# A change to a kernel

A Trainium2 kernel in raw Bass. Each change is traced through the code before it is run; then its result is given, and at the end why.

## The inputs

From the reference program:

~~~python
D_MODEL = 1024
BATCH = 1
SEQ = 256
DEPTH = 2
NORM_EPS = 1e-6
D_FF = 2816
FFN_RES_SCALE = 0.5
CONV_K = 4
SSD_HEADS = 16
SSD_HEAD_DIM = 64
SSD_WIDTH = SSD_HEADS * SSD_HEAD_DIM
SSD_GROUPS = 2
SSD_STATE = 128
SSD_CHUNK = 128
SSD_XBC = SSD_WIDTH + 2 * SSD_GROUPS * SSD_STATE
LRU_WIDTH = 1024
LRU_BLOCKS = 16
LRU_BLOCK_DIM = LRU_WIDTH // LRU_BLOCKS
LRU_C = 8.0
HYB_IN = SSD_WIDTH + SSD_XBC + SSD_HEADS + LRU_WIDTH + LRU_WIDTH
HYB_SPLITS = (SSD_WIDTH,
              SSD_WIDTH + SSD_XBC,
              SSD_WIDTH + SSD_XBC + SSD_HEADS,
              SSD_WIDTH + SSD_XBC + SSD_HEADS + LRU_WIDTH)
HYB_OUT = SSD_WIDTH + LRU_WIDTH
DIFF_HEADS = 8
DIFF_HEAD_DIM = 64
DIFF_WIDTH = DIFF_HEADS * 2 * DIFF_HEAD_DIM
Q_BLOCK = 128
ROPE_THETA = 500000.0
ROT_DIM = DIFF_HEAD_DIM // 4
N_EVEN = (DEPTH + 1) // 2
N_ODD = DEPTH // 2
kernel_name = "hybrid_ssd_rglru_diffattn_macaron"
~~~

The reference program's inputs, by name, type and shape:

~~~text
x: float32 [1, 256, 1024]
norm_ff1: float32 [2, 1024]
ffn1_gate: float32 [2, 1024, 2816]
ffn1_up: float32 [2, 1024, 2816]
ffn1_down: float32 [2, 2816, 1024]
norm_mix: float32 [2, 1024]
norm_ff2: float32 [2, 1024]
ffn2_gate: float32 [2, 1024, 2816]
ffn2_up: float32 [2, 1024, 2816]
ffn2_down: float32 [2, 2816, 1024]
hyb_w_in: float32 [1, 1024, 4624]
ssd_conv_w: float32 [1, 4, 1536]
ssd_conv_b: float32 [1, 1536]
ssd_dt_bias: float32 [1, 16]
ssd_a_log: float32 [1, 16]
ssd_d: float32 [1, 16]
ssd_norm: float32 [1, 1024]
lru_conv_w: float32 [1, 4, 1024]
lru_conv_b: float32 [1, 1024]
lru_w_ra: float32 [1, 16, 64, 64]
lru_b_ra: float32 [1, 1024]
lru_w_ix: float32 [1, 16, 64, 64]
lru_b_ix: float32 [1, 1024]
lru_lambda: float32 [1, 1024]
hyb_w_out: float32 [1, 2048, 1024]
dif_w_qkv: float32 [1, 1024, 3072]
dif_lq1: float32 [1, 64]
dif_lk1: float32 [1, 64]
dif_lq2: float32 [1, 64]
dif_lk2: float32 [1, 64]
dif_subln: float32 [1, 128]
dif_w_o: float32 [1, 1024, 1024]
final_norm: float32 [1024]
~~~

## The kernel

This version passes the check below. Parts that the changes do not touch are left out, as marked.

~~~python
import math
from contextlib import ExitStack
import numpy as np
import concourse.bass as bass
from concourse import mybir
P = 128
D, T, FF = 1024, 256, 2816
DT, FT = D // P, FF // P
TC = T // P
F32, F32R, BF16 = mybir.dt.float32, mybir.dt.float32r, mybir.dt.bfloat16
ALU, ACT, AX = mybir.AluOpType, mybir.ActivationFunctionType, mybir.AxisListType.X
EPS = 1e-6
RING = 4
# ... lines 14 to 18 left out
HEADS, HD = 16, 64
# ... lines 20 to 46 left out
def trunk(nc, a, out, phases=PHASES):
    ctx = ExitStack()
    with ctx:
# ... lines 50 to 53 left out
        raw = sb("raw", [P, RING, SLOT])
        whi = sb("whi", [P, RING, SLOT], F32R)
        wlo = sb("wlo", [P, RING, SLOT], F32R)
        h = sb("h", [P, DT, T])
        xn = sb("xn", [P, DT, 2, T], F32R)
        hid = sb("hid", [P, FT, 2, T], F32R)
# ... lines 60 to 70 left out
        psum = ctx.enter_context(nc.psum_tensor("psum", [P, 8, 512], F32))
        banks = [psum[:, i, :] for i in range(8)]
# ... lines 73 to 82 left out
        s_raw = [sem(f"s_raw{i}") for i in range(RING)]
        s_whi = sem("s_whi")
        s_wlo = sem("s_wlo")
        s_blk = sem("s_blk")
        s_h = sem("s_h")
# ... lines 88 to 91 left out
        s_acc = sem("s_acc")
# ... lines 93 to 113 left out
        s_out = sem("s_out")
        first = [0]
        for kind, _ in phases:
            first.append(first[-1] + PAIRS[kind])
        def hidden_before(n):
            return FT * sum(1 for kind, _ in phases[:n] if kind == "ffn")
        gu = arena[:, 0:1024].rearrange("p (b g t) -> p b g t", b=2, g=2)
        act_g = arena[:, 1024:1536].rearrange("p (b t) -> p b t", b=2)
        hu = arena[:, 1536:2048].rearrange("p (b t) -> p b t", b=2)
        cor = arena[:, 2048:3072].rearrange("p (b g t) -> p b g t", b=2, g=2)
        fin = arena[:, 4096:4096 + DT * T].rearrange("p (d t) -> p d t", d=DT)
        rb2 = rb[:].unsqueeze(1).to_broadcast([P, 2, T])
        def tile_of(buf, s, k):
            return buf[:, s, 0:k * P].rearrange("p (k m) -> p k m", k=k)
        def load(sp, b, s, src, k, ring_full=True):
            if ring_full and not (isinstance(b, int) and b < RING):
                sp.wait_ge(s_wlo, b - RING + 1)
            sp.dma_start(tile_of(raw, s, k), src).then_inc(s_raw[s], 16)
        def load_x(sp, i):
            tiles = slice(2 * i, 2 * i + 2)
            sp.dma_start(h[:, tiles, :], a["xT"].rearrange("(d p) t -> p d t", p=P)[:, tiles, :]).then_inc(s_x[i], 16)
        def split_hi(act, b, s, k, turn, ring_full=True):
            if ring_full and not (isinstance(b, int) and b < RING):
                act.wait_ge(s_blk, b - RING + 1)
            act.wait_ge(s_raw[s], turn * 16 + 16)
            act.activation(whi[:, s, 0:k * P], raw[:, s, 0:k * P], ACT.Copy).then_inc(s_whi, 1)
        def split_lo(dve, b, s, k):
# ... lines 141 to 158 stand in the diff
            hi, lo = tile_of(whi, s, k), tile_of(wlo, s, k)
            pe.wait_ge(s_whi, b + 1)
            for j in part or range(k):
                t = k0 + j
                if need:
                    need(t)
                pe.matmul(acc, hi[:, j, :], x[:, t, :, :], start=start and j == 0, stop=False)
            pe.wait_ge(s_wlo, b + 1)
            for j in part or range(k):
                mm = pe.matmul(acc[:, T:2 * T], lo[:, j, :], x[:, k0 + j, 0, :], start=False,
                               stop=stop and j == k - 1)
            if j == k - 1:
                mm.then_inc(s_blk, 1)
        def early_tiles(n):
            late = 2 if n and phases[n - 1][0] == "att" else 1
            return range(0, DT - late), range(DT - late, DT)
        def wide(g, m):
            return banks[(2 + m, m)[g]]
        def wide_parts(g):
            pair = psum[:, 2:4, :] if g == 0 else psum[:, 0:2, :]
            return pair[:, :, 0:T], pair[:, :, T:2 * T]
        def half(pair, m):
            return banks[pair % 2][:, m * T:(m + 1) * T]
        def both(pair):
            return banks[pair % 2][:, :].rearrange("p (g t) -> p g t", g=2)
        def convert_hi(act, pair, k, ring_full=True, blocks=2):
            for b in (2 * pair, 2 * pair + 1)[:blocks]:
                split_hi(act, b, b % RING, k, b // RING, ring_full)
        def convert_lo(dve, pair, k, hi_of_second=False, between=lambda: None):
            b = 2 * pair
            split_lo(dve, b, b % RING, k)
            between()
            b += 1
            if hi_of_second:
                s = b % RING
                dve.wait_ge(s_blk, b - RING + 1)
                dve.wait_ge(s_raw[s], b // RING * 16 + 16)
                dve.tensor_copy(whi[:, s, 0:k * P], raw[:, s, 0:k * P]).then_inc(s_whi, 1)
            split_lo(dve, b, b % RING, k)
        def read_out(eng, pair):
            if pair < 0:
                return
            n = max(m for m in range(len(phases)) if first[m] <= pair)
            kind, j = phases[n][0], pair - first[n]
            inner = {"ffn": FT, "hyb": 18, "att": 12}[kind]
            if j >= inner:
                eng.wait_ge(s_h, DT * n + (j - inner + 1) * (2 if kind == "att" else 1))
            elif kind == "ffn":
                eng.wait_ge(s_gu, hidden_before(n) + j + 1)
            elif kind == "hyb":
                eng.wait_ge(s_pr, j + 1)
            elif j < AH:
                eng.wait_ge(s_qraw, j + 1)
            else:
                eng.wait_ge(s_vraw, j - AH + 1)
# ... lines 214 to 218 left out
        def residual_hi(act, n, d):
            fresh(act, n, d)
            w = norm_weight(phases, n) + d
            if n == len(phases):
                act.activation(fin[:, d, :], h[:, d, :], ACT.Copy, scale=vec[:, w:w + 1]).then_inc(s_fw, 1)
                return
            act.activation(xn[:, d, 0, :], h[:, d, :], ACT.Copy, scale=vec[:, w:w + 1]).then_inc(s_xhi, 1)
            scalar_square(act, n, d)
        def residual_lo(dve, n, d):
            if n == len(phases):
                return
            if n:
                dve.wait_ge(s_h, DT * (n - 1) + d + 1)
            dve.wait_ge(s_xhi, DT * n + d + 1)
            w = norm_weight(phases, n) + d
            dve.scalar_tensor_tensor(xn[:, d, 1, :], h[:, d, :], vec[:, w:w + 1],
                                     xn[:, d, 0, :].bitcast(F32), ALU.mult, ALU.subtract).then_inc(s_xlo, 1)
            vector_sum(dve, n, d)
# ... lines 237 to 301 left out
        def last_sums(pe):
# ... lines 303 to 307 left out
            for c in range(TC):
                mm = pe.matmul(banks[4 + c][:, 0:1], sq[:, c * P:(c + 1) * P], ones[:, 0:1], start=False, stop=True)
            mm.then_inc(s_lsum, 1)
# ... lines 311 to 314 left out
        def last_spread(pe):
            pe.wait_ge(s_lrb, 1)
            for c in range(TC):
                mm = pe.matmul(banks[6][:, c * P:(c + 1) * P], last_scale[:, c:c + 1].to_broadcast([P, P]), cst("ident"),
                               start=True, stop=True)
            mm.then_inc(s_lbc, 1)
# ... lines 321 to 329 left out
        def add_residual(dve, n, d, acc, scale):
            dve.wait_ge(s_acc, DT * squares_before(n) + d + 1)
            dve.scalar_tensor_tensor(h[:, d, :], acc, scale, h[:, d, :], ALU.mult, ALU.add).then_inc(s_h, 1)
# ... lines 333 to 335 left out
        def ffn_sync(sp, n, i):
            gate, up, down = ffn_matrices(i)
            b0 = 2 * first[n]
            def gate_up(it, ring_full):
                for s in range(RING):
                    c = it * (2 * P) + (s // 2) * P
                    load(sp, it * RING + (b0 + s), s,
# ... lines 343 to 351 left out
            with sp.Fori(0, DT // 2) as it:
                for s in range(RING):
                    rows = down[(s % 2) * KD * P:(s % 2 + 1) * KD * P, :]
                    load(sp, it * RING + (b0 + 2 * FT + s), s,
                         rows[:, bass.ds(it * (2 * P) + (s // 2) * P, P)].rearrange("(k p) m -> p k m", p=P), KD)
        def ffn_tensor(pe, n, i):
            p0, p1, hb = first[n], first[n] + FT, hidden_before(n)
            def gate_up(p, g, need=None, before_up=lambda: None):
                for m in range(2):
                    if m == 1:
                        before_up()
                    for part in early_tiles(n) if need and m == 0 else (None,):
                        multiply_wide(pe, p * 2 + m, 2 * g + m, DT, xn, 0, wide(g, m), need=need if m == 0 else None,
                                      part=part)
            def down(p, g, need=None):
                for m in range(2):
                    multiply_wide(pe, p * 2 + m, 2 * g + m, KD, hid, m * KD, wide(0, g), start=m == 0, stop=m == 1,
                                  need=need)
            if n:
                read_out(pe, p0 - 2)
            gate_up(p0, 0, lambda t: pe.wait_ge(s_xlo, DT * n + t + 1), lambda: read_out(pe, p0 - 1))
# ... lines 373 to 378 left out
            read_out(pe, p1 - 2)
# ... lines 380 to 385 left out
        def ffn_scalar(act, n, i, before):
            p0, t0, hb = first[n], 2 * first[n] // RING, hidden_before(n)
            def corrections(p, g):
                act.wait_ge(s_blk, p * 2 + 2)
# ... lines 390 to 393 left out
            def hidden_hi(q, g, j):
                act.wait_ge(s_hu, q + 1)
                act.activation(hid[:, bass.ds(j, 1), 0, :].rearrange("p a t -> p (a t)"), hu[:, g, :],
                               ACT.Copy).then_inc(s_hhi, 1)
            for g in range(2):
                before[g]()
                if p0 + g == 0:
                    for d in range(1, DT):
                        residual_hi(act, 0, d)
# ... lines 403 to 407 left out
                else:
                    convert_hi(act, p0 + g, DT, n > 0)
# ... lines 410 to 418 left out
            for e in range(DT):
# ... lines 420 to 423 left out
                else:
                    if n + 1 == len(phases) and e == 2:
                        act.activation(small[:, 4:5], eps[:, 0:1], ACT.Sqrt).then_inc(s_table, 1)
                    residual_hi(act, n + 1, e - 2)
                convert_hi(act, p0 + FT + e, KD)
            return [lambda: residual_hi(act, n + 1, DT - 2), lambda: residual_hi(act, n + 1, DT - 1)]
        def ffn_vector(dve, n, i, before):
            p0, hb = first[n], hidden_before(n)
            def merge(p, q, g, early=False):
                dve.wait_ge(s_blk, p * 2 + 2)
# ... lines 434 to 444 left out
            def hidden_lo(q, g, j):
                dve.wait_ge(s_hhi, q + 1)
                v = hid[:, bass.ds(j, 1), :, :].rearrange("p a b t -> p (a b) t")
# ... lines 448 to 457 left out
            if n == 0:
                for d in range(1, DT):
                    residual_lo(dve, 0, d)
# ... lines 461 to 463 left out
            else:
                convert_lo(dve, p0, DT, between=before[1])
            convert_lo(dve, p0 + 1, DT)
# ... lines 467 to 473 left out
            for e in range(DT):
# ... lines 475 to 482 left out
                convert_lo(dve, p0 + FT + e, KD)
            return [lambda: down_out(dve, n, DT - 2), lambda: down_out(dve, n, DT - 1)]
        def down_out(dve, n, d):
            p = first[n] + FT + d
            dve.wait_ge(s_blk, 2 * p + 2)
            if n:
                dve.wait_ge(s_acc, DT * squares_before(n) + d + 1)
            acc = wide(0, d % 2)
            dve.scalar_tensor_tensor(h[:, d, :], acc[:, T:2 * T], 0.5, h[:, d, :], ALU.mult, ALU.add).then_inc(s_hr, 1)
            dve.wait_ge(s_hr, hidden_before(n) // FT * DT + d + 1)
            dve.scalar_tensor_tensor(h[:, d, :], acc[:, 0:T], 0.5, h[:, d, :], ALU.mult, ALU.add).then_inc(s_h, 1)
            residual_lo(dve, n + 1, d)
# ... lines 495 to 548 left out
        lrw = arena[:, 7168:9216].rearrange("p (t g m) -> p t g m", t=NL, g=2)
        lx_hi = grid(9216, 4)
        lr, li, la = grid(10240, 4), grid(11264, 4), grid(12288, 4)
        pad = arena[:, 13312:13312 + 4 * (T + 3)].rearrange("p (b m t) -> p b m t", b=2, m=2)
        cbm = grid(14348, 2, 3 * P)
        seg = grid(15116, 2, 3 * P)
        seg_z = grid(6400, 2, 3 * P)
        seg_p = grid(13312, 2, 3 * P)
        wdt = arena[:, 15884:16012].rearrange("p (k m) -> p k m", k=DT)
        cs = arena[0:HEADS, 16012:16268]
        csb = hid[:, 0:8, :, :].rearrange("p a b t -> p (a b) t").bitcast(F32)
        row = [arena[0:HEADS, 9216 + T * k:9216 + T * (k + 1)] for k in range(16)]
        X_, E_, U_, L_, D_, M_, DTR, DTA, NCS, ECS = row[:10]
        tok = small[:, 0:80]
        lam8 = small[:, 80:88]
        lt = [small[:, 88 + 8 * k:96 + 8 * k] for k in range(6)]
        arms = small[:, 136:138]
        yrms = small[:, 150:154].rearrange("p (g c) -> p g c", g=2)
        yrb = small[:, 154:158].rearrange("p (g c) -> p g c", g=2)
        ident, tri = cst("ident"), cst("tri")
        def seg_pair(m):
            return seg if m % 2 == 0 else seg_z if m < 4 else seg_p
        def seg_of(hd):
            return seg_pair(hd // 2)[:, hd % 2, :]
        def gate_of(k):
            return xbc[:, 8 + 2 * k:10 + 2 * k, :] if k < 2 else sz[:, 2 * k - 4:2 * k - 2, :]
        def lx(t):
# ... lines 576 to 582 stand in the diff
        def conv_tile(ct):
            if ct < NX:
                return xbc[:, CONV[ct], :], "ssd_conv", NX, CONV[ct]
            return lx(ct - NX), "lru_conv", NL, ct - NX
        def hyb_weights(pool):
            pool.memset(arena[:, 7168:9216], 0.0).then_inc(s_zero, 1)
            pool.wait_ge(s_zero, 1)
            for g, name in enumerate(("lru_w_ra", "lru_w_ix")):
                w = a[name][0].rearrange("(t q) i j -> q i t j", q=2)
                for q in range(2):
                    pool.dma_start(lrw[64 * q:64 * q + 64, :, g, 64 * q:64 * q + 64], w[q]).then_inc(s_hw, 16)
            pool.dma_start(wdt, a["hyb_w_in"][0][:, COL_DT:COL_DT + HEADS].rearrange("(k p) m -> p k m", p=P)
                           ).then_inc(s_hw, 16)
        def hyb_sync(sp, n, i):
            b = 2 * first[n]
            w_in, w_out = a["hyb_w_in"][0], a["hyb_w_out"][0]
            cols = [COL_XBC + P * t for t in CONV] + [COL_XB + P * t for t in range(NL)]
            cols += [COL_Z + P * t for t in range(NL)] + [COL_GATE + P * t for t in range(NL)]
            for j, c in enumerate(cols):
                if j == 18:
                    sp.wait_ge(s_cs, 1)
                    sp.dma_start(cs_rows[:, :], cs).then_inc(s_csd, 16)
                    sp.wait_ge(s_csd, 16)
                if j in (18, 20, 22, 24):
                    q = (j - 18) // 2
                    rows = cs_rows[4 * q:4 * q + 4, :].unsqueeze(0).to_broadcast([P, 4, T])
                    sp.dma_start(csb[:, 4 * q:4 * q + 4, :], rows).then_inc(s_csb[q], 16)
                load(sp, b, b % RING, w_in[:, c:c + P].rearrange("(k p) m -> p k m", p=P), DT)
                b += 1
            for d, q in OUT_BLOCKS:
                load(sp, b, b % RING, w_out[q * LW:(q + 1) * LW, d * P:(d + 1) * P]
                     .rearrange("(k p) m -> p k m", p=P), DT)
                b += 1
        def hyb_tensor(pe, n, i):
            p0 = first[n]
            def dt_product():
                pe.wait_ge(s_wdt, 1)
                for k in range(DT):
                    mm = pe.matmul(banks[3][0:HEADS, 0:T], wdt[:, k, :], h[:, k, :], start=k == 0, stop=k == DT - 1)
                mm.then_inc(s_dtp, 1)
            def rows_to_tokens():
                pe.wait_ge(s_cs, 1)
                for k, r in enumerate((DTR[:, 0:P], DTR[:, P:T], NCS[:, 0:P], NCS[:, P:T], ECS[:, 0:P])):
                    mm = pe.transpose(banks[3][:, 16 * k:16 * k + 16], r, ident[0:HEADS, 0:HEADS])
                mm.then_inc(s_tokp, 1)
# ... lines 628 to 634 left out
            def x_to_tokens(g):
# ... lines 636 to 640 left out
                for c in range(TC):
                    for m in range(2):
                        mm = pe.transpose(banks[(4, 2)[g % 2]][:, (2 * c + m) * P:(2 * c + m + 1) * P],
                                          xbc[:, 2 * g + m, c * P:(c + 1) * P], ident)
                mm.then_inc(s_xtp, 1)
# ... lines 646 to 667 left out
            def group_sums(g):
# ... lines 669 to 671 left out
                for c in range(TC):
                    for k in range(4):
                        mm = pe.matmul(banks[2 + g][:, T + c:T + c + 1],
                                       sz[:, 4 * g + k, c * P:(c + 1) * P], ones[:, 0:1], start=k == 0, stop=k == 3)
                mm.then_inc(s_ysum, 1)
            def group_scale(g):
# ... lines 678 to 680 left out
                for c in range(TC):
                    mm = pe.matmul(banks[2][:, c * P:(c + 1) * P], yrb[:, g, c:c + 1].to_broadcast([P, P]), ident,
                                   start=True, stop=True)
                mm.then_inc(s_ybc, 1)
            after = {s: [] for s in range(18)}
            after[0] += [dt_product]
            after[5] += [c_dot_b]
            after[6] += [rows_to_tokens]
            for g, s in enumerate((6, 7, 7, 8)):
                after[s] += [lambda g=g: x_to_tokens(g)]
            for m in range(8):
                after[8 + m] += [lambda m=m: head_y(2 * m), lambda m=m: head_y(2 * m + 1)]
            for k, s in enumerate((9, 10, 13, 14)):
                after[s] += [lambda k=k: lru_gates(2 * k), lambda k=k: lru_gates(2 * k + 1)]
            after[14] += [lambda: group_sums(0)]
            after[16] += [lambda: group_scale(0)]
            after[16] += [lambda: group_sums(1)]
            after[17] += [lambda: group_scale(1)]
            for j in range(18):
                read_out(pe, p0 + j - 2)
                for m in range(2):
                    b = 2 * (p0 + j) + m
                    for part in early_tiles(n) if j + m == 0 else (None,):
                        multiply(pe, b, b % RING, DT, xn, 0, half(p0 + j, m),
                                 need=(lambda t: pe.wait_ge(s_xlo, DT * n + t + 1)) if j + m == 0 else None, part=part)
                if j == 0:
                    token_sums(pe, n)
                for task in after[j]:
                    task()
# ... lines 710 to 720 stand in the diff
                act.wait_ge(s_pr, j + 1)
                for m in range(2):
                    o, name, _, c = conv_tile(2 * j + m)
                    k3 = (NX if name == "ssd_conv" else NL) * 3
                    act.activation(o, pad[:, j % 2, m, 3:3 + T], ACT.Identity, scale=column(name + "_w", k3 + c),
                                   bias=column(name + "_b", c)).then_inc(s_cv, 1)
            def conv_silu(j):
                for m in range(2):
                    act.wait_ge(s_tap, 6 * j + 5 + m)
                    o = conv_tile(2 * j + m)[0]
                    act.activation(o, o, ACT.Silu).then_inc(s_xc, 1)
            def softplus_exp():
                act.wait_ge(s_spx, 2)
                act.activation(E_, X_, ACT.Abs).then_inc(s_spe, 1)
                act.activation(lt[1], lt[0], ACT.Abs).then_inc(s_spe, 1)
                act.wait_ge(s_spe, 2)
                act.activation(E_, E_, ACT.Exp, scale=-1.0).then_inc(s_spe, 1)
                act.activation(lt[1], lt[1], ACT.Exp, scale=-1.0).then_inc(s_spe, 1)
                act.activation(arms[0:HEADS, 0:1], heads[:, 1:2], ACT.Exp).then_inc(s_spe, 1)
            def softplus_ln():
                act.wait_ge(s_spu, 2)
                act.activation(L_, U_, ACT.Ln).then_inc(s_spl, 1)
                act.activation(lt[3], lt[2], ACT.Ln).then_inc(s_spl, 1)
            def decay(hd):
                act.wait_ge(s_seg, hd + 1)
                v = seg_of(hd)
# ... lines 747 to 756 left out
                               bias=column("lru_b_ix", t)).then_inc(s_gs, 1)
            def decays_of_lru(k):
                act.wait_ge(s_gs, 8 * k + 8)
                for t in range(4 * k, 4 * k + 4):
                    act.activation(la[:, t % 4, :], lr[:, t % 4, :], ACT.Exp, scale=nlam8[:, t:t + 1]).then_inc(s_at, 1)
                act.wait_ge(s_at, 8 * k + 4)
                for t in range(4 * k, 4 * k + 4):
                    act.activation(lr[:, t % 4, :], lr[:, t % 4, :], ACT.Tanh, scale=lam8[:, t:t + 1]).then_inc(s_at, 1)
            def mult_of_lru(k):
                act.wait_ge(s_v, 3 * k + 2)
                act.activation(lr[:, :, :], lr[:, :, :], ACT.Sqrt, scale=SQRT_UP).then_inc(s_mu, 1)
            def silu_z(k):
                act.wait_ge(s_pr, 12 + 2 * k)
                v = sz[:, 4 * k:4 * k + 4, :]
                act.activation(v, v, ACT.Silu).then_inc(s_sz, 1)
            def gelu(k):
                act.wait_ge(s_pr, 15 + k)
                v = gate_of(k)
                act.activation(v, v, ACT.Gelu_apprx_tanh).then_inc(s_gl, 1)
            def lru_hi(k):
                act.wait_ge(s_yb, k + 1)
                for m in range(2):
                    act.activation(hid[:, 8 + 2 * k + m, 0, :], gate_of(k)[:, m, :], ACT.Copy).then_inc(s_bhi, 1)
            def group_rms(g):
                act.wait_ge(s_ysum, g + 1)
                act.activation(yrms[:, g, :], banks[2 + g][:, T:T + TC], ACT.Sqrt, scale=1.0 / 512,
                               bias=eps[:, 0:1]).then_inc(s_yrms, 1)
# ... lines 784 to 790 stand in the diff
            for m in range(8):
                todo[8 + m] += [lambda m=m: decay(2 * m), lambda m=m: decay(2 * m + 1)]
            todo[15] += [lambda: silu_z(1)]
            for j in range(10):
                todo[j + 2] += [lambda j=j: conv_first(j)]
            todo[2] += [softplus_exp]
            todo[3] += [softplus_ln]
            for k, s in enumerate((11, 12, 15)):
                todo[s] += [lambda k=k: gates(2 * k), lambda k=k: gates(2 * k + 1)]
            todo[12] += [lambda: decays_of_lru(0)]
# ... lines 801 to 812 stand in the diff
                    act.wait_ge(s_wlo, 2 * (p0 + s))
                convert_hi(act, p0 + s, DT, blocks=1 if s in ROUNDED_BY_VECTOR else 2)
                if s == 1:
# ... lines 816 to 827 stand in the diff
            links = [0]
            def link(ins):
                ins.then_inc(s_sp, 1)
                links[0] += 1
                dve.wait_ge(s_sp, links[0])
            def scaled(j, dst):
                dve.wait_ge(s_blk, 2 * (p0 + j) + 2)
                dve.tensor_tensor(dst, both(p0 + j), rb2, ALU.mult).then_inc(s_pr, 1)
            def conv_taps(j):
                for k in (2, 1, 0):
                    for m in range(2):
                        o, name, step, c = conv_tile(2 * j + m)
                        if j == 0:
                            dve.wait_ge(s_wdt, 2)
                        if k == 2:
                            dve.wait_ge(s_cv, 2 * j + m + 1)
                        else:
                            dve.wait_ge(s_tap, 6 * j + 2 * (2 - k) + m - 1)
                        dve.scalar_tensor_tensor(o, pad[:, j % 2, m, k:k + T], column(name + "_w", k * step + c), o,
                                                 ALU.mult, ALU.add).then_inc(s_tap, 1)
            def dt_weights():
                dve.wait_ge(s_hw, 80)
                w = norm_weight(phases, n)
                dve.tensor_tensor(wdt, wdt, vec[:, w:w + DT].unsqueeze(2).to_broadcast([P, DT, HEADS]),
                                  ALU.mult).then_inc(s_wdt, 1)
                dve.memset(pad[:, :, :, 0:3], 0.0).then_inc(s_wdt, 1)
            def softplus_args():
# ... lines 855 to 925 left out
            def lru_mult2(k):
                dve.wait_ge(s_at, 8 * k + 8)
                dve.wait_ge(s_ix, k + 1)
                t = lxb(k)
                dve.tensor_tensor(t, la[:, :, :], la[:, :, :], ALU.mult).then_inc(s_v, 1)
                dve.wait_ge(s_v, 3 * k + 1)
                dve.scalar_tensor_tensor(lr[:, :, :], t, 1.0, lr[:, :, :], ALU.add, ALU.mult).then_inc(s_v, 1)
            def lru_scan(k):
                dve.wait_ge(s_mu, k + 1)
                dve.scalar_tensor_tensor(li[:, :, :], lr[:, :, :], SQRT_UP ** -0.5, li[:, :, :], ALU.mult,
                                         ALU.mult).then_inc(s_v, 1)
                dve.wait_ge(s_v, 3 * k + 3)
                for t in range(4 * k, 4 * k + 4):
                    dve.tensor_tensor_scan(lh[:, t, :], la[:, t % 4, :], li[:, t % 4, :], 0.0, ALU.mult,
                                           ALU.add).then_inc(s_hl, 1)
            def gate_scaled(k):
                if k >= 2:
                    dve.wait_ge(s_ysum, 1)
                scaled(14 + k, gate_of(k))
            def lru_out(k):
                dve.wait_ge(s_gl, k + 1)
                dve.wait_ge(s_hl, 2 * k + 2)
                v = gate_of(k)
                dve.tensor_tensor(v, v, lh[:, 2 * k:2 * k + 2, :], ALU.mult).then_inc(s_yb, 1)
            def lru_lo(k):
                dve.wait_ge(s_yb, k + 1)
                for m in range(2):
                    dve.wait_ge(s_bhi, 2 * k + m + 1)
                    t = 8 + 2 * k + m
                    dve.tensor_tensor(hid[:, t, 1, :], gate_of(k)[:, m, :], hid[:, t, 0, :].bitcast(F32),
                                      ALU.subtract).then_inc(s_blo, 1)
            def y_rrms(g):
                dve.wait_ge(s_yrms, g + 1)
                dve.reciprocal(yrb[:, g, :], yrms[:, g, :]).then_inc(s_yrb, 1)
            def y_norm(g):
                dve.wait_ge(s_ybc, g + 1)
                dve.wait_ge(s_yg, 2 * g + 2)
                for t in range(4 * g, 4 * g + 4):
                    dve.scalar_tensor_tensor(xbc[:, t, :], xbc[:, t, :], column("ssd_norm", t), banks[2][:, 0:T],
                                             ALU.mult, ALU.mult).then_inc(s_yn, 1)
            def y_lo(t):
                dve.wait_ge(s_yn, t + 1)
# ... lines 968 to 974 stand in the diff
            todo[4] += [lambda: softplus_ratio(U_, D_, M_)]
            todo[5] += [steps_of_dt]
            todo[6] += [sums_of_dt]
            todo[7] += [lambda: take_cb(0), lambda: take_cb(1)]
            for g, s in enumerate((8, 9, 9, 10)):
                todo[s] += [lambda g=g: take_x(g)]
            todo[15] += [lambda: lru_scan(0)]
# ... lines 982 to 991 stand in the diff
            def read_pair(j):
                if j < 10:
                    scaled(j, pad[:, j % 2, :, 3:3 + T])
                elif j < 14:
# ... lines 996 to 1005 stand in the diff
                if s == 8:
                    take_tok()
                if 8 <= s < 16:
                    exponents(s - 8)
                if s == 19:
                    y_norm(1)
                    for t in range(4, 8):
                        y_lo(t)
                convert_lo(dve, p0 + s, DT, s in ROUNDED_BY_VECTOR, before[1] if s == 0 else lambda: None)
                if s == 1:
# ... lines 1016 to 1034 stand in the diff
            def lru_ix(k):
                pool.wait_ge(s_gs, 8 * k + 8)
                pool.tensor_tensor(li[:, :, :], li[:, :, :], lxb(k), ALU.mult).then_inc(s_ix, 1)
            def gate_y(k):
                pool.wait_ge(s_sz, k // 2 + 1)
                pool.wait_ge(s_yr, 2 * k + 2)
                y, z = xbc[:, 2 * k:2 * k + 2, :], sz[:, 2 * k:2 * k + 2, :]
                pool.tensor_tensor(y, y, z, ALU.mult).then_inc(s_yg, 1)
                pool.wait_ge(s_yg, k + 1)
                pool.tensor_tensor(z, y, y, ALU.mult).then_inc(s_ysq, 1)
            lru_ix(0)
            for k in range(3):
                gate_y(k)
            lru_ix(1)
            gate_y(3)
        s_lamin = sem("s_lamin")
        s_lam = sem("s_lam")
        s_lamp = sem("s_lamp")
        s_lame = sem("s_lame")
        s_mask = sem("s_mask")
        s_t1 = sem("s_t1")
        s_qraw = sem("s_qraw")
        s_vraw = sem("s_vraw")
        s_rbt = sem("s_rbt")
        s_rtok = sem("s_rtok")
        s_rope = sem("s_rope")
        s_qt = [sem(f"s_qt{i}") for i in range(2)]
# ... lines 1062 to 1101 left out
        O_BANK, OT_BANK, VT_BANK = (2, 2, 6, 2), (3, 3, 3, 5), (4, 4, 4, 5)
# ... lines 1103 to 1107 left out
        def out_acc(n, k):
            if k < 4:
                return (half(first[n] + 12, 0), half(first[n] + 13, 0), banks[4][:, 0:T], banks[7][:, 0:T])[k]
            return half(first[n] + 12 + k // 2, k % 2)
# ... lines 1112 to 1120 left out
        def att_sync(sp, n, i):
# ... lines 1122 to 1125 left out
            for j, c in enumerate(cols):
                if j % 2 == 0 and j >= 8:
                    turn(sp, j // 2 - 4)
                load(sp, b, b % RING, w[:, c:c + P].rearrange("(k p) m -> p k m", p=P), DT)
                b += 1
            for d in range(DT):
                load(sp, b, b % RING, wo[:, d * P:(d + 1) * P].rearrange("(k p) m -> p k m", p=P), DT)
                b += 1
        def att_tensor(pe, n, i):
# ... lines 1135 to 1138 left out
            def scale_to_tokens():
                pe.wait_ge(s_lame, 1)
                pe.wait_ge(s_rb, n + 1)
                for c in range(TC):
                    mm = pe.matmul(banks[3][:, 2 + c:3 + c], rb[:, c * P:(c + 1) * P], ident[:, 0:1], start=True,
                                   stop=True)
                mm.then_inc(s_rbt, 1)
            def scores(t):
# ... lines 1147 to 1153 left out
                for rows, cols, at_, to in ((0, P, 0, P), (P, T, P, W3)):
                    for c in range(2):
                        q, k = (qr[64 * c:64 * c + 64, t % 2, g, :] for g in range(2))
                        mm = pe.matmul(banks[5 + c][:, at_:to], q[:, rows:rows + P], k[:, 0:cols], start=False,
                                       stop=to == W3)
                mm.then_inc(s_sc, 1)
            def weights_turned(t):
# ... lines 1161 to 1163 left out
                for k in range(3):
                    mm = pe.transpose(banks[7][:, k * P:k * P + P], aa[:, t % 2, k * P:k * P + P], ident)
                mm.then_inc(s_tr, 1)
            def v_turned(i):
# ... lines 1168 to 1172 left out
                for c in range(TC):
                    for m in range(2):
                        mm = pe.transpose(banks[VT_BANK[i]][:, (2 * c + m) * P:(2 * c + m + 1) * P],
                                          vf[:, i % 2, m * T + c * P:m * T + c * P + P], ident)
                mm.then_inc(s_vtp, 1)
            def outputs(i):
# ... lines 1179 to 1186 left out
                for m in range(2):
# ... lines 1188 to 1192 left out
                    mm = pe.matmul(o[:, P:T], ats[:, t, T:W3], v1, start=False, stop=True)
                mm.then_inc(s_o, 1)
            def outputs_turned(i):
# ... lines 1196 to 1203 left out
                for k in range(4):
                    mm = pe.transpose(banks[OT_BANK[i]][:, k * P:(k + 1) * P], on[:, i % 2, k, :], ident)
                mm.then_inc(s_ot, 1)
# ... lines 1207 to 1218 left out
            for j in range(12):
                read_out(pe, p0 + j - 2)
                for m in range(2):
                    b = 2 * (p0 + j) + m
                    for part in early_tiles(n) if j + m == 0 else (None,):
                        multiply(pe, b, b % RING, DT, xn, 0, half(p0 + j, m),
                                 need=(lambda t: pe.wait_ge(s_xlo, DT * n + t + 1)) if j + m == 0 else None, part=part)
# ... lines 1226 to 1229 left out
            def out_block(k, part=None):
                b = 2 * (p0 + 12) + k
                if part is None or part[0] == 0:
# ... lines 1233 to 1236 left out
                    else:
                        read_out(pe, p0 + (10, 11, 0, 0, 12, 12, 13, 13)[k])
                multiply(pe, b, b % RING, DT, hid, 0, out_acc(n, k),
                         need=(lambda t: pe.wait_ge(s_olo, t // 2 + 1)) if k == 0 else None, part=part)
# ... lines 1241 to 1258 left out
        def att_scalar(act, n, i, before):
# ... lines 1260 to 1263 left out
            def exponentials(t):
                act.wait_ge(s_nm, t + 1)
                for qb, (lo, hi) in enumerate(QB):
                    for c in range(2):
                        k = 2 * qb + c
                        act.activation(pr[:, t % 2, c, lo:hi], banks[5 + c][:, lo:hi], ACT.Exp, scale=0.125,
# ... lines 1270 to 1276 left out
            def take_qk(t):
                act.wait_ge(s_blk, 2 * (p0 + t) + 2)
# ... lines 1279 to 1282 left out
            def take_v(i):
                act.wait_ge(s_blk, 2 * (p0 + AH + i) + 2)
# ... lines 1285 to 1305 left out
            def output_hi(i):
                act.wait_ge(s_ot, i + 1)
                act.activation(hid[:, 2 * i:2 * i + 2, 0, :], banks[OT_BANK[i]][:, :].rearrange("p (m t) -> p m t", m=2),
# ... lines 1309 to 1324 left out
            for s in range(14):
# ... lines 1326 to 1330 left out
                convert_hi(act, p0 + s, DT)
# ... lines 1332 to 1341 left out
            for s in (14, 15):
                convert_hi(act, p0 + s, DT)
                for m in range(2):
                    residual_hi(act, n + 1, 2 * (s - 14) + m)
            return [lambda: [residual_hi(act, n + 1, d) for d in (4, 5)],
                    lambda: [residual_hi(act, n + 1, d) for d in (6, 7)]]
        def att_vector(dve, n, i, before):
# ... lines 1349 to 1380 left out
            def maxima(t):
                dve.wait_ge(s_sc, t + 1)
                for qb, (lo, hi) in enumerate(QB):
                    dve.tensor_reduce(mx[:, t % 2, 2 * qb:2 * qb + 2], scores_ps[:, :, lo:hi], AX,
# ... lines 1385 to 1387 left out
            def head_weights(t):
# ... lines 1389 to 1398 left out
                for qb, (lo, hi) in enumerate(QB):
                    link(dve.tensor_scalar(tmp[:, lo:hi], pr[:, b, 1, lo:hi], rc[:, b, 2 * qb + 1:2 * qb + 2], lam,
                                           ALU.mult, ALU.mult))
                    link(dve.scalar_tensor_tensor(aa[:, b, lo:hi], pr[:, b, 0, lo:hi], rc[:, b, 2 * qb:2 * qb + 1],
                                                  tmp[:, lo:hi], ALU.mult, ALU.subtract))
# ... lines 1404 to 1411 left out
            def output_lo(i):
                dve.wait_ge(s_ohi, i + 1)
                dve.scalar_tensor_tensor(hid[:, 2 * i:2 * i + 2, 1, :],
                                         banks[OT_BANK[i]][:, :].rearrange("p (m t) -> p m t", m=2), wsub,
                                         hid[:, 2 * i:2 * i + 2, 0, :].bitcast(F32), ALU.mult,
# ... lines 1417 to 1428 left out
            for s in range(14):
# ... lines 1430 to 1433 left out
                convert_lo(dve, p0 + s, DT, between=before[1] if s == 0 else lambda: None)
# ... lines 1435 to 1444 left out
            def out_pair(e, between=lambda: None):
                p = p0 + 12 + e
                dve.wait_ge(s_blk, 2 * p + 2)
                for m in range(2):
                    add_residual(dve, n, 2 * e + m, out_acc(n, 2 * e + m), 1.0)
                between()
                for m in range(2):
                    residual_lo(dve, n + 1, 2 * e + m)
            for s in (14, 15):
                out_pair(s - 14, lambda: convert_lo(dve, p0 + s, DT))
# ... lines 1455 to 1484 left out
        def _(act):
# ... lines 1486 to 1488 left out
            before = [lambda: residual_hi(act, 0, 0), lambda: None]
# ... lines 1490 to 1496 left out
        def _(dve):
# ... lines 1498 to 1500 left out
            before = [lambda: residual_lo(dve, 0, 0), lambda: None]
# ... lines 1502 to 1526 left out
def tables():
# ... lines 1528 to 1535 left out
    half = rot // 2
# ... lines 1537 to 1539 left out
    for c in range(P // hd):
        for r in range(half):
            lo, hi = c * hd + r, c * hd + half + r
            cos[lo] = cos[hi] = np.cos(ang[:, r])
            sin[lo] = sin[hi] = np.sin(ang[:, r])
            sin[lo] = -sin[lo]
# ... lines 1546 to 1574 left out
~~~

## The check

Each version is built for the chip and then run in the instruction-level simulator with its race detector on. The run must end, and the outputs must be finite and agree with the reference within bounds. A version can fail by a data race, a semaphore race, a deadlock, NaN or inf, wrong values, a read of memory that it has not written, or a refusal by the build. The simulator fills memory that was never written with NaN and refuses most reads of bytes that still belong to an earlier tile.

## Change 1, to the kernel above

~~~diff
--- before.py
+++ after.py
@@ -141,18 +141,19 @@
             dve.wait_ge(s_whi, b + 1)
             dve.tensor_tensor(wlo[:, s, 0:k * P], raw[:, s, 0:k * P], whi[:, s, 0:k * P].bitcast(F32),
                               ALU.subtract).then_inc(s_wlo, 1)
-        def multiply(pe, b, s, k, x, k0, acc, start=True, stop=True, need=None, part=None):
+        def multiply(pe, b, s, k, x, k0, acc, start=True, stop=True, need=None, part=None, shared=False):
             hi, lo = tile_of(whi, s, k), tile_of(wlo, s, k)
             pe.wait_ge(s_whi, b + 1)
             for j in part or range(k):
                 t = k0 + j
                 if need:
                     need(t)
-                pe.matmul(acc, hi[:, j, :], x[:, t, 0, :], start=start and j == 0, stop=False)
-                pe.matmul(acc, hi[:, j, :], x[:, t, 1, :], start=False, stop=False)
+                pe.matmul(acc, hi[:, j, :], x[:, t, 0, :], start=start and j == 0, stop=False, skip_group_check=shared)
+                pe.matmul(acc, hi[:, j, :], x[:, t, 1, :], start=False, stop=False, skip_group_check=shared)
             pe.wait_ge(s_wlo, b + 1)
             for j in part or range(k):
-                mm = pe.matmul(acc, lo[:, j, :], x[:, k0 + j, 0, :], start=False, stop=stop and j == k - 1)
+                mm = pe.matmul(acc, lo[:, j, :], x[:, k0 + j, 0, :], start=False, stop=stop and j == k - 1,
+                               skip_group_check=shared)
             if j == k - 1:
                 mm.then_inc(s_blk, 1)
         def multiply_wide(pe, b, s, k, x, k0, acc, start=True, stop=True, need=None, part=None):
@@ -576,7 +577,9 @@
             return xbc[:, 8 + t, :] if t < 4 else lx_hi[:, t - 4, :]
         CONV = [8, 9, 10, 11, 0, 1, 2, 3, 4, 5, 6, 7]
         ROUNDED_BY_VECTOR = (15, 16)
-        OUT_BLOCKS = [(0, 0), (1, 0), (0, 1), (1, 1)] + [(d, q) for d in range(2, DT) for q in range(2)]
+        OUT_BLOCKS = [(d, q) for q in range(2) for d in range(DT)]
+        def out_sum(d):
+            return banks[(5, 7, 0, 1)[d // 2]][:, d % 2 * T:(d % 2 + 1) * T]
         def column(name, c):
             return vec[:, VEC[name] + c:VEC[name] + c + 1]
         CB_BANK = (6, 2)
@@ -710,11 +713,11 @@
             def ready(t):
                 pe.wait_ge(s_ylo if t < 8 else s_blo, t % 8 + 1)
             for k, (d, q) in enumerate(OUT_BLOCKS):
-                if q == 0:
-                    read_out(pe, p0 + 16 + d)
+                if q == 0 and d in (4, 6):
+                    read_out(pe, p0 + 14 + d // 2)
                 b = 2 * (p0 + 18) + k
-                multiply(pe, b, b % RING, DT, hid, 8 * q, half(p0 + 18 + d, 0), start=q == 0, stop=q == 1,
-                         need=ready if d == 0 else None)
+                multiply(pe, b, b % RING, DT, hid, 8 * q, out_sum(d), start=q == 0 and d % 2 == 0, stop=q == 1,
+                         need=ready if d == 0 else None, shared=True)
         def hyb_scalar(act, n, i, before):
             p0 = first[n]
             def conv_first(j):
@@ -784,7 +787,7 @@
             def y_hi(t):
                 act.wait_ge(s_yn, t + 1)
                 act.activation(hid[:, t, 0, :], xbc[:, t, :], ACT.Copy).then_inc(s_yhi, 1)
-            todo = {s: [] for s in range(20)}
+            todo = {s: [] for s in range(26)}
             for j in range(6):
                 todo[j + 3] += [lambda j=j: conv_silu(j)]
             todo[16] += [lambda: gates(6), lambda: gates(7)]
@@ -801,12 +804,15 @@
             todo[13] += [lambda: silu_z(0)]
             todo[14] += [lambda: mult_of_lru(0)]
             todo[16] += [lambda: decays_of_lru(1)]
-            todo[17] += [lambda: gelu(0), lambda: group_rms(0)]
-            todo[18] += [lambda: group_rms(1), lambda: mult_of_lru(1), lambda: gelu(1)]
-            todo[18] += [lambda: lru_hi(0)] + [lambda t=t: y_hi(t) for t in range(4)]
+            todo[17] += [lambda: group_rms(0)]
+            todo[18] += [lambda: group_rms(1)] + [lambda t=t: y_hi(t) for t in range(4)]
             todo[19] += [lambda t=t: y_hi(t) for t in range(4, 8)]
-            todo[19] += [lambda: lru_hi(1), lambda: gelu(2), lambda: gelu(3)]
-            for s in range(20):
+            todo[19] += [lambda: mult_of_lru(1), lambda: gelu(0), lambda: gelu(1)]
+            todo[20] += [lambda: gelu(2), lambda: gelu(3), lambda: lru_hi(0), lambda: lru_hi(1)]
+            todo[21] += [lambda: lru_hi(2), lambda: lru_hi(3)]
+            for d in range(4):
+                todo[24 + d // 2] += [lambda d=d: residual_hi(act, n + 1, d)]
+            for s in range(26):
                 if s < 2:
                     before[s]()
                 if s - 1 in ROUNDED_BY_VECTOR:
@@ -816,12 +822,7 @@
                     token_rms(act, n)
                 for task in todo[s]:
                     task()
-            for k in (2, 3):
-                lru_hi(k)
-            for s in range(20, 26):
-                convert_hi(act, p0 + s, DT)
-                residual_hi(act, n + 1, s - 20)
-            return [lambda: residual_hi(act, n + 1, DT - 2), lambda: residual_hi(act, n + 1, DT - 1)]
+            return [lambda: [residual_hi(act, n + 1, d) for d in (4, 5, 6)], lambda: residual_hi(act, n + 1, 7)]
         nlam8 = small[:, 138:146]
         def hyb_vector(dve, n, i, before):
             p0 = first[n]
@@ -968,7 +969,11 @@
                 dve.wait_ge(s_yhi, t + 1)
                 dve.tensor_tensor(hid[:, t, 1, :], xbc[:, t, :], hid[:, t, 0, :].bitcast(F32),
                                   ALU.subtract).then_inc(s_ylo, 1)
-            todo = {s: [] for s in range(20)}
+            def out_tile(d):
+                dve.wait_ge(s_blk, 2 * (p0 + 18) + OUT_BLOCKS.index((d, 1)) + 1)
+                add_residual(dve, n, d, out_sum(d), 1.0)
+                residual_lo(dve, n + 1, d)
+            todo = {s: [] for s in range(26)}
             todo[0] += [dt_weights]
             todo[2] += [softplus_args]
             todo[3] += [softplus_u]
@@ -982,10 +987,13 @@
             for m in range(8):
                 todo[10 + m] += [lambda m=m: take_y(m)]
             todo[13] += [lambda: lru_mult2(0)]
-            todo[17] += [lambda: lru_mult2(1), lambda: lru_out(0), lambda: y_rrms(0)]
-            todo[18] += [lambda: y_norm(0), lambda: y_rrms(1), lambda: lru_scan(1), lambda: lru_out(1)]
-            todo[18] += [lambda: lru_lo(0)] + [lambda t=t: y_lo(t) for t in range(4)]
-            todo[19] += [lambda: lru_lo(1)]
+            todo[17] += [lambda: y_rrms(0)]
+            todo[18] += [lambda: y_norm(0), lambda: y_rrms(1)] + [lambda t=t: y_lo(t) for t in range(4)]
+            todo[19] += [lambda: lru_mult2(1)]
+            todo[20] += [lambda: lru_scan(1), lambda: lru_out(0), lambda: lru_out(1)]
+            todo[21] += [lambda: lru_out(2), lambda: lru_out(3)] + [lambda k=k: lru_lo(k) for k in range(4)]
+            for d in range(4):
+                todo[24 + d // 2] += [lambda d=d: out_tile(d)]
             for j in range(10):
                 todo[j + 2] += [lambda j=j: conv_taps(j)]
             todo[7] += [scale_of_lambda]
@@ -996,10 +1004,10 @@
                     scaled(j, sz[:, 2 * (j - 10):2 * (j - 10) + 2, :])
                 else:
                     gate_scaled(j - 14)
-            for s in range(20):
+            for s in range(26):
                 if s == 0:
                     before[0]()
-                if s >= 2:
+                if 2 <= s < 20:
                     read_pair(s - 2)
                 if 9 <= s < 17:
                     decay_products(s - 9)
@@ -1016,19 +1024,7 @@
                     token_scale(dve, n)
                 for task in todo[s]:
                     task()
-            for k in (2, 3):
-                lru_out(k)
-            for k in (2, 3):
-                lru_lo(k)
-            def out_tile(d, between=lambda: None):
-                p = p0 + 18 + d
-                dve.wait_ge(s_blk, 2 * (p0 + 18) + OUT_BLOCKS.index((d, 1)) + 1)
-                add_residual(dve, n, d, half(p, 0), 1.0)
-                between()
-                residual_lo(dve, n + 1, d)
-            for s in range(20, 26):
-                out_tile(s - 20, lambda: convert_lo(dve, p0 + s, DT))
-            return [lambda: out_tile(DT - 2), lambda: out_tile(DT - 1)]
+            return [lambda: [out_tile(d) for d in (4, 5, 6)], lambda: out_tile(7)]
         def lxb(k):
             return xbc[:, 8:12, :] if k == 0 else lx_hi[:, :, :]
         def hyb_gpsimd(pool, n):
~~~

### Trace

1. Hunks in order.
- `multiply` gains `shared`, passed as `skip_group_check`.
- `OUT_BLOCKS` becomes q-major (k = 8q + d). The new `out_sum(d)` puts d 0,1 in bank 5, d 2,3 in bank 7, d 4,5 in bank 0 and d 6,7 in bank 1, in halves of 256 columns.
- PE out loop: `read_out` only at d 4 and 6, `start` only for even d at q 0.
- Scalar: the loop runs to 26. `mult_of_lru(1)`, `gelu`, `lru_hi` and `residual_hi` move, and the returned lambdas change.
- Vector: the loop runs to 26. `lru_mult2(1)`, `lru_scan(1)`, `lru_out`, `lru_lo` and `out_tile` move.
- Touched, among others: s_blk, s_whi, s_wlo, s_pr, s_v, s_mu, s_hl, s_gl, s_yb, s_bhi, s_blo, s_h, and `hid`, `h`.

2. Accumulation flags. k=0 (d 0) starts bank 5 and writes columns 0:256. k=1 (d 1) has no start. The Trainium skill, PSUM — Partial Sum Buffer, states that a first matmul clears the written-bits of the whole bank on its quadrants, and that later groups on disjoint columns overwrite where the bits are clear. All outputs span 128 partitions, so d 1 overwrites, then accumulates. No further start reaches bank 5 before k=8 and k=9 add q=1. Banks 7, 0 and 1 follow the same pattern, so the sums are right.

3. `read_out` for banks 0 and 1. d=4 gives pair p0+16, and `s_pr >= 17`. d=6 gives p0+17, and `s_pr >= 18`. `first[n]` for hyb follows an ffn of 22+8 = 30 pairs, so pair p0+16 is in bank 0 and pair p0+17 in bank 1, matching `(5, 7, 0, 1)`. The reads are `gate_scaled(2)` at vector s=18 and `gate_scaled(3)` at s=19, and both come before anything that depends on those blocks. This check closes.

4. Earlier users of banks 5 and 7. The bank lines of `head_y`, `lru_gates`, `take_y` and `gates` are left out, so whether any of them uses bank 5 or 7 is not read here. k=0 waits `s_ylo >= 1`, from `y_lo(0)` at vector s=18. That follows `take_y(7)` at s=17 and `s_yhi` from ACT s=18, which follows `gates(7)` at s=16. Readers up to those points are covered by queue position.

5. Weight ring against the new waits. Block b0+k, with b0 = 2(p0+18), needs `convert_hi` and `convert_lo` at s = 18 + k//2. `split_hi` waits `s_blk >= b-3`.
- ACT s=20 converts k=4,5 and needs k=0,1 done. These need `s_ylo` up to 8.
- `y_lo(4..7)` runs at vector s=19 before `convert_lo`, and waits `s_yhi` 5..8 from ACT `todo[19]`, after `convert_hi` of k=2,3.
- That conversion needs pair p0+17 done, which does not depend on `y_lo(4..7)`.
- `y_norm(1)` needs `group_scale(1)`, then `y_rrms(1)` (vector 18), then `group_rms(1)` (ACT 18).

No cycle forms here.

6. The LRU tail.
- ACT `todo[19]`: `y_hi(4..7)` first, then `mult_of_lru(1)` waits `s_v >= 5`. Vector s=19 does `y_lo(7)`, `convert_lo` of k=2,3, then `lru_mult2(1)`, bringing s_v to 5.
- `gelu(0)` and `gelu(1)` wait `s_pr` 15 and 16, which are long met.
- Vector s=20: `convert_lo` needs ACT s=20 `convert_hi`, which follows `gelu(1)`. Then `lru_scan(1)` waits `s_mu >= 2`, and `lru_out(0)` and `lru_out(1)` wait `s_gl` 1,2 and `s_hl` 2,4.
- ACT s=20: `gelu(2)` and `gelu(3)` wait `s_pr` 17,18, then `lru_hi(0)` and `lru_hi(1)` wait `s_yb` 1,2 from vector s=20.
- Vector s=21: `convert_lo` of k=6,7, `lru_out(2)`, `lru_out(3)` (`s_hl` 6, 8), then `lru_lo(0..3)`, waiting `s_bhi` up to 8 from ACT `todo[21]`, which waits `s_yb` 3,4.
- k=8 waits `s_blo` 1..8. ACT s=22 converts k=8,9 after k=4,5.

Every wait has a producer upstream of it.

7. Aliasing after the moves. `lru_mult2(1)` writes `lx_hi` after `s_ix >= 2`, and `lr` after `s_at >= 16`. `lru_scan(1)` reads `lr` after `s_mu`. `gate_of(2)` and `gate_of(3)` sit in `sz[0:4]`, written behind `s_ysum >= 1` as before. `lru_hi` writes `hid[8..15]`, now later than before, and `csb` is `hid[0:8]`. Each counting semaphore is still incremented in index order by one engine.

8. `out_tile` against PE in a shared bank. `out_tile(d)` waits `s_blk >= b0 + 8 + d + 1`, which covers the blocks through k=8+d and no later one. For even d, PE then runs k=9+d into the other half of the same bank. The question is whether anything orders the vector read of the bank after that block. The Trainium skill, PSUM — Partial Sum Buffer, states that a TensorE write and a VectorE read on one bank and quadrant collide even on disjoint columns.

9. d=0 at vector s=24. The same step first runs `convert_lo` of k=12,13. `split_lo` waits `s_whi >= b0+14` for k=13, and ACT's `split_hi` of k=13 waited `s_blk >= b0+13-3 = b0+10`, so k=9 is done. Bank 5 is finished before `out_tile(0)` and `out_tile(1)`.

10. d=2 at vector s=25. `convert_lo` of k=15 implies `s_blk >= b0+12`, so k=11 is done. Bank 7 is quiet for `out_tile(2)` and `out_tile(3)`.

11. d=4,5,6 in `before[0]` of the next ffn. The vector queue reaches them after `out_tile(3)`, knowing only k ≤ 11. `out_tile(4)` waits `s_blk >= b0+13`, so k=12 is done. Its `add_residual` also waits `s_acc`, which counts the norm sums at the start of phase n (`squares_before(n)`) and says nothing of k=13. Block k=13 (d 5) has `s_whi` and `s_wlo` already met from s=24, so PE starts its 24 matmuls into `banks[0][:, 256:512]` the moment k=12 ends. At that same moment the vector engine reads `banks[0][:, 0:256]` on all 128 partitions. No line orders the two.

12. `out_tile(5)` waits k=13, while PE is in bank 1, so it is clean. `out_tile(6)` waits `s_blk >= b0+15` (k=14) and reads `banks[1][:, 0:256]`. Meanwhile k=15, converted at s=25, writes `banks[1][:, 256:512]`. This is a second unordered pair of the same kind. In the old code each tile had `half(p, 0)` in alternating banks, so the reader and the writer sat in different banks.

13. Next phase. `read_out(pe, p0 - 2)` has j=24 and waits `s_h >= 8n+7`; the first gate product goes to bank 2. `read_out(pe, p0 - 1)` waits `8n+8` before bank 1 is reused. The s_h increments run d 0..7 in order, and `residual_hi` runs 0..7 in order. `residual_lo(d)` waits `s_xhi` from `residual_hi(d)`, which ACT runs at the matching step after its conversions. No deadlock forms. `xn` is not read by the out blocks, which use `hid`.

14. Weighing. The flags, the ring and the LRU reordering close on printed waits. Tiles 0 to 3 are protected through the conversion chain. Tiles 4 and 6 are read from banks 0 and 1 while PE writes the sibling half, with no ordering on any schedule and real overlap in time. The bytes are disjoint, so the version would pass only if the detector tracked bytes rather than banks. The forecast is a PSUM bank conflict, first at `out_tile(4)` against block k=13.

Verdict before the run: it fails with a data race (chance of passing: 30 in 100).

### Result

The version failed with a data race.

~~~text
PsumBankConflict: PSUM bank conflict (core 0): DVE READ(psum) and the earlier PE WRITE(psum) both use PSUM bank 0, partitions 0-31, and nothing orders them: the earlier instruction is PE instruction #2376 and engine DVE is only synchronized with PE instructions through #2352.
Prior Instruction I-2582 :  PE Matmult out=[dt.float32@psum_set+256:[[4096, 128], [1, 256]]] in=[dt.float32r@hid_set+7680:[[11264, 128], [1, 256]], dt.float32r@wlo_set+2304:[[5632, 128], [1, 128]]] start_tensor_calc=False stop_tensor_calc=True tile_size=(128, 128) tile_position=(0, 0)  update:S[s_blk]++1
Current Instruction I-7917 : DVE TensorScalarPtr wait:S[s_acc]>=5 out=[dt.float32@h_set+1024:[[2048, 128], [1, 256]]] in=[dt.float32@psum_set:[[4096, 128], [1, 256]], 1, dt.float32@h_set+1024:[[2048, 128], [1, 256]]] op0=AluOpType.mult reverse0=False op1=AluOpType.add reverse1=False apply_transpose=False is_tensor_scalar_addr=False is_scalar_tensor_tensor=True is_tensor_tensor_scan=False negate_second_output=False  update:S[s_h]++1
~~~

## Trying a fix

Steps 11 and 12 found this fault. I-7917 is `out_tile(4)`, reading bank 0 with `s_acc>=5`; PE #2376 ends block k=13, and DVE knows only #2352, the end of k=12. The wait must cover both tiles of a bank, d=6 included.

~~~diff
--- before.py
+++ after.py
@@ -971,5 +971,5 @@
                                   ALU.subtract).then_inc(s_ylo, 1)
             def out_tile(d):
-                dve.wait_ge(s_blk, 2 * (p0 + 18) + OUT_BLOCKS.index((d, 1)) + 1)
+                dve.wait_ge(s_blk, 2 * (p0 + 18) + OUT_BLOCKS.index((d // 2 * 2 + 1, 1)) + 1)
                 add_residual(dve, n, d, out_sum(d), 1.0)
                 residual_lo(dve, n + 1, d)
~~~

Tiles 4 and 5 now wait for k=13, and tiles 6 and 7 for k=15, so PE has left the bank before either half is read. The later blocks were converted at steps 24 and 25 and need nothing from `out_tile`, so no cycle forms. The next phase reaches banks 0 and 1 only behind `read_out`. What remains is a hidden fault in left-out code of the next phase, which seems unlikely. Chance of passing: 87 in 100.

The patched version passed the check.

The run confirms that waiting through k=13 and k=15 orders these reads; the patched version was not run on a chip. It cures the fault. For tiles 0 and 2 the longer wait only states order they already inherited. It gives up reading tiles 4 and 6 ahead of their sibling blocks. "The wait must cover both tiles of a bank" is too strong: a TensorE wait on `s_h` before k=13 and k=15 would also order the pairs. "Need nothing from `out_tile`" is too wide as well: the vector engine's conversion of k=14 and k=15 at step 25 stands behind `out_tile(0)` and `out_tile(1)` in its queue. No cycle forms, because those two need only blocks up to k=9. The `out_tile(6)` part was not tested alone.

## Why change 1 failed

The rule comes from the Trainium skill, PSUM — Partial Sum Buffer: two engines must not use one bank and quadrant at once, even on disjoint columns. On a chip, where the two accesses overlap in time, the run would end with status 1004 and the reads would mostly be wrong. The unchanged kernel alternated banks with `half(p0 + 18 + d, 0)` and guarded reuse with `read_out`.

The trace in hindsight. Step 11 decided it, after step 8 stated the bank rule. Step 7's last sentence is too wide: for the pairs in `ROUNDED_BY_VECTOR`, `s_whi` is incremented by the scalar engine in `split_hi` and by the vector engine in `convert_lo`; the change leaves that as it was and it plays no part in the failure. The overlap in time claimed in steps 11 and 14 is not shown by the message, which reports only that nothing orders the two accesses. The result settles step 14's doubt: between two engines in PSUM, the detector goes by bank and partitions, not bytes. Slot 1 in `wlo_set+2304` fits step 3's 30 pairs, since b = 96 + 13 = 109 and 109 % 4 = 1. Among the steps resting on left-out lines: step 3 (`PAIRS` and the phase order), step 4 (earlier users of banks 5 and 7) and step 11 (what `s_acc` counts, and where `before[0]` is called). Step 12's pair in bank 1 was never reported by a run, since the first conflict ended the failing one; the patched version, which orders that pair too, passed.

To carry over. When a change packs two accumulators into halves of one PSUM bank, check that each read-out is ordered against every matmul into the same bank and quadrant, the other half's included. The read-out may wait for the matmul or the matmul for the read-out, directly or through an inherited wait. Test the last tiles separately, because the ring waits that covered earlier tiles end there.
